# A change to a kernel

A Trainium2 kernel in raw Bass. Each change is traced through the code before it is run; then its result is given, and at the end why.

## The inputs

From the reference program:

~~~python
D_MODEL = 1024
BATCH = 1
SEQ = 256
DEPTH = 1
DEC_BATCH = 8
DEC_SEQ = 4
PAST_LEN = 2048
PAGE_SIZE = 128
POOL_WINDOWS = (2, 4, 8, 16)
POOL_GROUPS = 4
POOL_GROUP_DIM = D_MODEL // 8
D_POOL = POOL_GROUPS * POOL_GROUP_DIM
POOL_BUF = 16 - 1
RET_HEADS = 4
RET_DK = D_MODEL // 8
RET_DV = D_MODEL // 4
D_RET_K = RET_HEADS * RET_DK
D_RET_V = RET_HEADS * RET_DV
RET_CHUNK = 128
ROPE_BASE = 10000.0
IN_WIDTHS = (D_POOL, D_RET_K, D_RET_K, D_RET_V, D_RET_V, D_MODEL, D_MODEL)
D_IN = D_POOL + 2 * D_RET_K + 2 * D_RET_V + 2 * D_MODEL
N_EXPERTS = 64
TOP_K = 8
N_GROUPS = 8
TOPK_GROUPS = 4
D_EXPERT = D_MODEL // 4
ROUTED_SCALE = 2.5
N_MOD = 6
EPS = 1e-6
kernel_name = "hybrid_pool_retention_moe_decode_step"
_drawn_inputs = setup_inputs
def setup_inputs(seed: int = 0) -> dict:
    key = jax.random.key(seed)
    ks = jax.random.split(key, 32)
    nrm = jax.random.normal
    f32 = jnp.float32
    inp = {
        "x_prompt": nrm(ks[0], (BATCH, SEQ, D_MODEL), f32),
        "x_sample": nrm(ks[1], (DEC_BATCH, DEC_SEQ, D_MODEL), f32),
        "c_prompt": nrm(ks[2], (BATCH, D_MODEL), f32),
        "c_sample": nrm(ks[3], (DEC_BATCH, D_MODEL), f32),
        "state_pool": nrm(ks[4], (DEPTH, DEC_BATCH, POOL_BUF, D_POOL), f32),
        "state_ret": 0.5 * nrm(ks[5], (DEPTH, DEC_BATCH, RET_HEADS, RET_DK, RET_DV), f32),
        "w_ada": 0.5 * D_MODEL ** -0.5 * nrm(ks[6], (DEPTH, D_MODEL, N_MOD * D_MODEL), f32),
        "b_ada": 0.01 * nrm(ks[7], (DEPTH, N_MOD * D_MODEL), f32),
        "g_norm1": 1.0 + 0.01 * nrm(ks[8], (DEPTH, D_MODEL), f32),
        "w_in": D_MODEL ** -0.5 * nrm(ks[9], (DEPTH, D_MODEL, D_IN), f32),
        "w_pool_group": POOL_GROUP_DIM ** -0.5 * nrm(ks[10], (DEPTH, POOL_GROUPS, POOL_GROUP_DIM, POOL_GROUP_DIM), f32),
        "pool_scale": 1.0 + 0.1 * nrm(ks[11], (DEPTH, D_POOL), f32),
        "w_branch_pool": D_POOL ** -0.5 * nrm(ks[12], (DEPTH, D_POOL, D_MODEL), f32),
        "w_branch_ret": D_RET_V ** -0.5 * nrm(ks[13], (DEPTH, D_RET_V, D_MODEL), f32),
        "w_out": D_MODEL ** -0.5 * nrm(ks[14], (DEPTH, D_MODEL, D_MODEL), f32),
        "g_norm2": 1.0 + 0.01 * nrm(ks[15], (DEPTH, D_MODEL), f32),
        "w_router": D_MODEL ** -0.5 * nrm(ks[16], (DEPTH, D_MODEL, N_EXPERTS), f32),
        "b_router": 0.01 * nrm(ks[17], (DEPTH, N_EXPERTS), f32),
        "w_exp_gate": D_MODEL ** -0.5 * nrm(ks[18], (DEPTH, N_EXPERTS, D_MODEL, D_EXPERT), f32),
        "w_exp_up": D_MODEL ** -0.5 * nrm(ks[19], (DEPTH, N_EXPERTS, D_MODEL, D_EXPERT), f32),
        "w_exp_down": D_EXPERT ** -0.5 * nrm(ks[20], (DEPTH, N_EXPERTS, D_EXPERT, D_MODEL), f32),
        "w_sh_gate": D_MODEL ** -0.5 * nrm(ks[21], (DEPTH, D_MODEL, D_EXPERT), f32),
        "w_sh_up": D_MODEL ** -0.5 * nrm(ks[22], (DEPTH, D_MODEL, D_EXPERT), f32),
        "w_sh_down": D_EXPERT ** -0.5 * nrm(ks[23], (DEPTH, D_EXPERT, D_MODEL), f32),
        "g_final": 1.0 + 0.01 * nrm(ks[24], (D_MODEL,), f32),
    }
    return inp
def setup_inputs(seed=0):
    import zlib
    import numpy as np
    out = dict(_drawn_inputs(seed))
    spreads = {}
    factors = {}
    for name, (base, spread) in spreads.items():
        noise = np.random.default_rng([zlib.crc32(name.encode()), seed]).standard_normal(out[name].shape)
        drawn = base * np.exp(spread * noise) if base else spread * noise
        out[name] = __import__('jax').numpy.asarray(drawn.astype(out[name].dtype))
    for name, factor in factors.items():
        out[name] = (out[name] * factor).astype(out[name].dtype)
    return out
~~~

## The kernel

This version passes the check below. Parts that the changes do not touch are left out, as marked.

~~~python
from contextlib import ExitStack
import numpy as np
import concourse.bass as bass
from concourse import mybir
ALU = mybir.AluOpType
ACT = mybir.ActivationFunctionType
F32 = mybir.dt.float32
F32R = mybir.dt.float32r
I32 = mybir.dt.int32
AX_X = mybir.AxisListType.X
P = 128
D = 1024
KD = D // P
SEQ, DEC_B, DEC_L = 256, 8, 4
NS = DEC_B * DEC_L
T = SEQ + NS
TOK = [(0, P), (P, P), (SEQ, NS)]
PAST = 2048
WINDOWS = (2, 4, 8, 16)
PB = 15
G = 4
DV = 256
CHUNK = 128
NMOD = 6
NSEQ = 1 + DEC_B
E = 64
NG, EG = 8, 8
DE = 256
SCALE_OUT = 2.5
EPS = 1e-6
BC = 512
RING = 3
LOW = -1e30
C_ID, C_SWAP, C_ONES = 0, P, 2 * P
C_COS = 3 * P
C_SIN = C_COS + T
C_INTRA = C_SIN + T
C_QDEC = C_INTRA + G * P
C_INTRAS = C_QDEC + G * (CHUNK + NS)
C_ICNT = C_INTRAS + G * NS
C_KDEC = C_ICNT + G * 16
C_KDECS = C_KDEC + G
C_ROWB = C_KDECS + G
C_UP = C_ROWB + DEC_B
C_SLOT = C_UP + P
C_ENUM = C_SLOT + 64
C_OVER = C_ENUM + 1
C_FULL = C_OVER + 40
C_QUAD = C_FULL + 4
C_TWO = C_QUAD + 9
NC_COLS = C_TWO + 64
C = 64
KEY0 = 1000.0
MAX_OVER = 36
NCH = E + 40
MIN_Q, MAX_Q = E // 4, (E + MAX_OVER) // 4
Z_U, Z_Q, Z_K, Z_G, Z_A, Z_B = 0, 4, 8, 12, 20, 28
NZ = 36
V_ADA, V_G1, V_G2, V_GF, V_PS = 0, 48, 56, 64, 72
NV = 76
def log_decays():
    f = np.float32
    return np.log(f(1.0) - np.power(f(2.0), f(-5.0) - np.arange(G, dtype=f))).astype(f)
def shape_constants():
# ... lines 65 to 70 left out
    pos = np.concatenate([np.arange(SEQ), np.tile(PAST + np.arange(DEC_L), DEC_B)]).astype(f)
# ... lines 72 to 96 left out
    c[:, C_TWO:C_TWO + C] = np.tile(np.eye(C), (2, 1))
    return c.astype(np.float32)
def bcast(ap, at, n):
    wide = ap.unsqueeze(at)
    shape = list(wide.shape)
    shape[at] = n
    return wide.broadcast_to(shape)
def build(nc, consts, x_prompt, x_sample, c_prompt, c_sample, state_pool, state_ret, w_ada, b_ada, g_norm1,
# ... lines 105 to 110 left out
    with ExitStack() as ctx:
        def sb(name, shape):
            return ctx.enter_context(nc.sbuf_tensor(name, shape, F32))
        def sb_r(name, shape):
            return ctx.enter_context(nc.sbuf_tensor(name, shape, F32R))
        def sem(name):
            return ctx.enter_context(nc.semaphore(name))
        xT = sb("xT", [P, KD, T])
        hT = sb("hT", [P, KD, T])
        cst = sb("cst", [P, NC_COLS])
        modT = sb("modT", [P, NMOD * KD, NSEQ])
        vecT = sb("vecT", [P, NV])
        cT = sb("cT", [P, KD, NSEQ])
        gs = sb("gs", [P, KD, NSEQ])
        rstd = sb("rstd", [P, T])
        wpg = sb("wpg", [P, G, P])
        wrt = sb("wrt", [P, KD, E])
# ... lines 128 to 130 left out
        def mb(name, shape):
            return mixer.enter_context(nc.sbuf_tensor(name, shape, F32))
        ring = mb("ring", [P, RING, KD * BC])
        split = ExitStack()
        t_hi, t_lo = ([split.enter_context(nc.sbuf_tensor(f"t_{name}{j}", [P, KD, P], F32R)) for j in range(4)]
                      for name in ("hi", "lo"))
        x_hi = split.enter_context(nc.sbuf_tensor("x_hi", [P, KD, T], F32R))
        x_lo = split.enter_context(nc.sbuf_tensor("x_lo", [P, KD, T], F32R))
        split.close()
        S = mb("S", [P, G, DEC_B, DV])
        scratch = mb("scratch", [P, 5100])
        v = mb("v", [P, 3, D])
        zT = mb("zT", [P, NZ, T])
        SP0 = mb("SP0", [P, G, DV])
# ... lines 145 to 150 left out
        PC = 4 * 2 * DE
# ... lines 152 to 177 left out
        ids = ctx.enter_context(nc.sbuf_tensor("ids", [1, NCH], I32))
        nquads = ctx.enter_context(nc.sbuf_tensor("nquads", [1, 1], I32))
        routing = ExitStack()
        rwork = routing.enter_context(nc.sbuf_tensor("rwork", [P, 1800], F32))
# ... lines 182 to 187 left out
        ident = cst[:, C_ID:C_ID + P]
        swap = cst[:, C_SWAP:C_SWAP + P]
        ones = cst[:, C_ONES:C_ONES + P]
        xin = scratch[:, 0:3 * D].rearrange("p (t d) -> p t d", t=3)
        vrow = scratch[:, 3072:3072 + P]
        crow = scratch[0:NSEQ, 3200:3200 + D]
        prow = sT[:, :, :].rearrange("p u t -> p (u t)")[0:DEC_B * PB, 0:G * P]
        LP, LS = SEQ + PB, DEC_L + PB
        PW = G * LP + G * DEC_B * LS
        extp = scratch[:, 0:G * LP].rearrange("p (g l) -> p g l", g=G)
        exts = scratch[:, G * LP:PW].rearrange("p (g b l) -> p g b l", g=G, b=DEC_B)
        sumA = scratch[:, PW:2 * PW]
        sumB = scratch[:, 2 * PW:3 * PW]
        assert 3 * PW <= 5100
        arow = SP0[0:NSEQ, :, :].rearrange("p h e -> p (h e)").rearrange("p (u c) -> p u c", u=2)
        kblk = scratch[0:NS, 0:DEC_B * G * P].rearrange("p (b n) -> p b n", b=DEC_B)
        ktoks = sT[:, :, :].rearrange("p u t -> p (u t)")[0:NS, 0:G * P]
        bank = [ctx.enter_context(nc.psum_tensor(f"bank{i}", [P, 512], F32)) for i in range(8)]
# ... lines 206 to 208 left out
            def __init__(self):
                self.n = 0
            def take(self, k=1):
                a = self.n
                self.n += k
                return a if k == 1 else range(a, a + k)
        def bk(ringno, n):
            return ringno * 4 + n % 4
        def fill_wait(pe, r, n, more=0):
            if isinstance(more, int) and n + 4 * more < 4:
                return
            pe.wait_ge(free[bk(r, n)], n // 4 + more)
        def read_wait(eng, r, n, more=0):
            eng.wait_ge(ready[bk(r, n)], n // 4 + 1 + more)
        def drain_wait(eng, r, n, more=0):
            eng.wait_ge(free[bk(r, n)], n // 4 + 1 + more)
        Z, Y = Tiles(), Tiles()
        z_x = Z.take(KD)
        z_vec = Z.take()
        z_n1 = Z.take()
        z_ara = Z.take(4)
        y_moda = Y.take()
        z_vt = Z.take(8)
        z_uqk = Z.take(12)
        z_swap = Z.take(8)
        z_v = Z.take(6)
        z_pool = Z.take()
        z_tail = Z.take(2)
        z_kt = Z.take(3)
        z_fm = Z.take(24)
        z_arb = Z.take(8)
        y_modb = Y.take()
        z_pg = Z.take(4)
        y_sc, y_s0, y_s1, y_ss, y_hn, z_o = [], [], [], [], [], []
        for h in range(G + 1):
# ... lines 244 to 257 left out
        Z_END, Y_END = Z.n, Y.n
        mready = [sem(f"mready{i}") for i in range(8)]
        mfree = [sem(f"mfree{i}") for i in range(8)]
        M = Tiles()
# ... lines 262 to 274 left out
        M_TURN = 32
# ... lines 276 to 291 left out
        def m_fill_wait(pe, n, more=0):
            if n >= 8:
                pe.wait_ge(mfree[n % 8], n // 8 + more)
        def m_read_wait(eng, n, more=0):
            eng.wait_ge(mready[n % 8], n // 8 + 1 + more)
        def m_drain_wait(eng, n, more=0):
            eng.wait_ge(mfree[n % 8], n // 8 + 1 + more)
        ld = {k: sem(f"loaded_{k}") for k in ("consts", "x", "small", "pool", "state", "wpg", "router")}
        ring_in = [sem(f"ring_in{i}") for i in range(RING)]
        stored = sem("stored")
        S_ = {}
        for name in ("eps", "arow_t", "xT_sq", "h1", "rot", "qd_s", "pm", "kbl", "osq", "sig_ab", "silu_g",
                     "gated", "merged", "x1_sq", "h2", "router_set", "x2_sq", "yT", "gates_s", "yh_s", "sg_s", "xh_s", "xs_hi", "hh_s", "hl_s", "w_used", "y_staged",
                     "hi_done", "tile_hi", "tile_lo", "x_hi", "x_lo", "lo_done", "lo_pool",
                     "sel_s", "no_s", "chunks_s", "tables_s", "oh_s", "ohg_s", "zero_s"):
            S_[name] = sem(name)
        dve_chain = sem("dve_chain")
        N_ADA_A, N_UQK, N_V, N_FM, N_ADA_B = 4, 3, 2, 6, 8
# ... lines 310 to 312 left out
        n_adab = n_fm + N_FM
        n_bp = n_adab + N_ADA_B
        n_br = n_bp + 1
        n_wo = n_br + 2
        n_end = n_wo + 2
        last_fill = {n_bp: (0, z_a[-1])}
        last_fill.update({j: (0, z_ara[j]) for j in range(N_ADA_A)})
        last_fill.update({n_adab + j: (0, z_arb[j]) for j in range(N_ADA_B)})
        N_TILES = 4 * (N_V + N_UQK + N_FM)
        TILES_PER_TURN = 4 * RING
        def raw_tile(t):
            return wblk(N_ADA_A + t // 4)[:, :, t % 4 * P:(t % 4 + 1) * P]
        last_fill.update({n_br + j: (0, z_r[4 * j + 3]) for j in range(2)})
        last_fill.update({n_wo + j: (0, z_m[4 * j + 3]) for j in range(2)})
        def slot(n):
            return n % RING
        def wblk(n):
            return ring[:, slot(n), :].rearrange("p (k c) -> p k c", k=KD)
        def arrived(pe, n, more=0):
            pe.wait_ge(ring_in[slot(n)], 16 * (n // RING + 1) + more)
        def cols(w, c0):
            return w.rearrange("(k p) c -> p k c", p=P)[:, :, bass.ds(c0, BC)]
        win, wada = w_in[0], w_ada[0]
        raw_in = [sem(f"raw_in{j}") for j in range(4)]
        shared_in = [sem(f"shared_in{j}") for j in range(3)]
        loads = [16 if i % 6 >= 4 else 32 for i in range(12)]
        PER_TURN = sum(loads[i] for i in range(0, 12, 4))
        def piece_loaded(eng, i, q):
            v = (i // 12) * PER_TURN + sum(loads[j] for j in range(i % 4, i % 12 + 1, 4))
            eng.wait_ge(raw_in[i % 4], q * PER_TURN + v)
        def gate_up_rows(ap):
            return ap.rearrange("p (k f) -> p k f", k=4)
        def low_wait(eng, kind, s, q):
            if kind in (0, 4):
                eng.wait_ge(S_["lo_pool"], q * 4 + (2 * s + {0: 1, 4: 2}[kind]))
            else:
                eng.wait_ge(S_["lo_done"], q * 8 + (4 * s + {1: 1, 2: 2, 3: 3, 5: 4}[kind]))
        def by_chunk(ap):
            return ap.rearrange("p f (j s) -> p f j s", j=2)
        def down_rows(ap):
            return ap.rearrange("p (f d) -> p f d", f=2)
        rat = [0]
        def part(n):
            rat[0] += n
            return rwork[:, rat[0] - n:rat[0]]
        def by_token(n):
            return part(3 * n).rearrange("p (t e) -> p t e", t=3)
# ... lines 360 to 370 left out
        N_FRONT_STORES = 1 + 2 + 1 + G
        block = ctx.enter_context(nc.Block())
        def load_turns(eng):
            eng.wait_ge(S_["chunks_s"], 1)
            return eng.value_load(nquads[0:1, 0:1], min_val=MIN_Q, max_val=MAX_Q)
        @block.sync
        def _(sp):
# ... lines 378 to 380 left out
            sp.dma_start(crow[0:1, :], c_prompt).then_inc(ld["small"], 16)
            sp.dma_start(crow[1:NSEQ, :], c_sample).then_inc(ld["small"], 16)
            for row, src, n in ((V_ADA, b_ada, 48), (V_G1, g_norm1, 8), (V_G2, g_norm2, 8), (V_PS, pool_scale, 4)):
                sp.dma_start(vrow[row:row + n, :], src[0].rearrange("(r c) -> r c", c=P)).then_inc(ld["small"], 16)
            sp.dma_start(vrow[V_GF:V_GF + 8, :], g_final.rearrange("(r c) -> r c", c=P)).then_inc(ld["small"], 16)
            def used(n):
                if n in last_fill:
                    read_wait(sp, *last_fill[n])
                if N_ADA_A <= n <= n_adab:
                    sp.wait_ge(S_["tile_lo"], 4 * (n - N_ADA_A + 1))
            def stream(n, src):
                if n >= RING:
                    used(n - RING)
                sp.dma_start(wblk(n), src).then_inc(ring_in[slot(n)], 16)
            def load_gate_up(dst, wg, wu, half, arrive):
                for m, w in enumerate((wg, wu)):
                    sp.dma_start(gate_up_rows(dst)[:, :, m * DE:(m + 1) * DE], w[:, 4 * half:4 * half + 4, :])\
                      .then_inc(arrive, 16)
            def routed(e):
                return (w_exp_gate[0, bass.ds(e, 1)].rearrange("a (k p) f -> p (a k) f", p=P),
                        w_exp_up[0, bass.ds(e, 1)].rearrange("a (k p) f -> p (a k) f", p=P),
                        w_exp_down[0, bass.ds(e, 1)].rearrange("a (f p) d -> p (a f) d", p=P))
            for j in range(N_ADA_A):
                stream(j, cols(wada, BC * j))
            sp.dma_start(prow, state_pool[0].rearrange("b r c -> (b r) c")).then_inc(ld["pool"], 16)
            for j in range(N_V):
                stream(n_v + j, cols(win, BC * (N_UQK + j)))
# ... lines 408 to 410 left out
            sp.dma_start(wrt[:, :, :], w_router[0].rearrange("(k p) e -> p k e", p=P)).then_inc(ld["router"], 16)
            sp.dma_start(brow[:, :], bcast(b_router[0], 0, P)).then_inc(ld["router"], 16)
            for j in range(N_FM):
                stream(n_fm + j, cols(win, BC * (N_UQK + N_V + j)))
            sp.dma_start(new_pool_sample[0, :, 0:PB - DEC_L, :], state_pool[0, :, DEC_L:PB, :]).then_inc(stored, 16)
            for j in range(N_ADA_B):
# ... lines 417 to 419 left out
                    for h in range(G):
                        sp.dma_start(S[:, h, :, :], state_ret[0, :, h].rearrange("b d e -> d b e"))\
                          .then_inc(ld["state"], 16)
                stream(n_adab + j, cols(wada, BC * (N_ADA_A + j)))
            used(n_bp - RING)
            sp.dma_start(ring[:, slot(n_bp), :].rearrange("p (k c) -> p k c", k=G),
                         w_branch_pool[0].rearrange("(k p) c -> p k c", p=P)).then_inc(ring_in[slot(n_bp)], 16)
            for n in z_tail:
                drain_wait(sp, 0, n)
            sp.dma_start(new_pool_prompt[0, 0], ptail[0:PB, 0, :]).then_inc(stored, 16)
            sp.dma_start(new_pool_sample[0, :, PB - DEC_L:PB, :],
# ... lines 431 to 479 left out
        def _(pe):
            def done(ins, r, n):
                ins.then_inc(ready[bk(r, n)], 1)
            def out(r, n):
                return bank[bk(r, n)]
            def sums(r, n, rows, arrive=None):
                fill_wait(pe, r, n)
                for k, row in enumerate(rows):
                    if arrive is not None:
                        pe.wait_ge(arrive, k + 1)
                    last = pe.matmul(out(r, n)[:, 0:T], ones, row, start=(k == 0), stop=(k == len(rows) - 1))
                done(last, r, n)
            def ada(n0, z, y):
                fill_wait(pe, 1, y)
                def turn(j):
                    drain_wait(pe, 0, z[j])
                    for f in range(4):
                        c = (4 * j + f) * NSEQ
                        last = pe.transpose(out(1, y)[:, c:c + NSEQ], arow[:, j % 2, f * P:(f + 1) * P],
                                            ident[0:NSEQ, 0:NSEQ])
                    return last
                for j in range(len(z)):
                    arrived(pe, n0 + j)
                    fill_wait(pe, 0, z[j])
                    for k in range(KD):
                        last = pe.matmul(out(0, z[j])[0:NSEQ, :], cT[:, k, :], wblk(n0 + j)[:, k, :],
                                         start=(k == 0), stop=(k == KD - 1))
                    done(last, 0, z[j])
                    if j > 0:
                        turn(j - 1).then_inc(S_["arow_t"], 1)
                done(turn(len(z) - 1), 1, y)
            def feature_major(z0, w, srcT, kt=KD, nf=4, more=0):
                for f in range(nf):
                    fill_wait(pe, 0, z0 + f, more)
                    for k in range(kt):
                        last = pe.matmul(out(0, z0 + f)[:, 0:T], w[:, k, f * P:(f + 1) * P], srcT[:, k, :],
                                         start=(k == 0), stop=(k == kt - 1))
                    done(last, 0, z0 + f)
            pe.wait_ge(ld["consts"], 16)
            pe.wait_ge(ld["x"], 32)
            for k in range(KD):
                n = z_x[k]
                fill_wait(pe, 0, n)
                for t, (t0, w) in enumerate(TOK):
                    last = pe.transpose(out(0, n)[:, t0:t0 + w], xin[0:w, t, k * P:(k + 1) * P], ident[0:w, 0:w])
# ... lines 525 to 535 left out
            def projected(z, t, more=0):
                fill_wait(pe, 0, z, more)
                pe.wait_ge(S_["tile_lo"], t + 1 + more * 4)
                for k in range(KD):
                    if t == 0:
                        pe.wait_ge(S_["x_lo"], k + 1)
                    pe.matmul(out(0, z)[:, 0:T], t_hi[t % 4][:, k, :], x_hi[:, k, :], start=(k == 0), stop=False)
                    pe.matmul(out(0, z)[:, 0:T], t_hi[t % 4][:, k, :], x_lo[:, k, :], start=False, stop=False)
                    last = pe.matmul(out(0, z)[:, 0:T], t_lo[t % 4][:, k, :], x_hi[:, k, :], start=False,
                                     stop=(k == KD - 1))
                done(last, 0, z)
# ... lines 547 to 591 left out
            def scores(h):
                n = y_sc[h]
                fill_wait(pe, 1, n)
                for t, (t0, w) in enumerate(TOK):
                    last = pe.matmul(out(1, n)[0:w, t0:t0 + w], zT[:, Z_K + h, t0:t0 + w], zT[:, Z_Q + h, t0:t0 + w],
                                     start=True, stop=True)
                done(last, 1, n)
            def state_step(n, h, c):
                fill_wait(pe, 1, n)
                done(pe.matmul(out(1, n)[:, 0:DV], ktok[:, c, h * P:(h + 1) * P], v[:, c, h * DV:(h + 1) * DV],
                               start=True, stop=True), 1, n)
            def head_sums(h):
                pe.wait_ge(S_["osq"], h + 1)
                sums(1, y_hn[h], [hT[:, 4 + 2 * (h % 2) + et, :] for et in range(2)])
# ... lines 606 to 662 left out
            def filled(ins, n):
                ins.then_inc(mready[n % 8], 1)
            def mout(n):
                return bank[n % 8]
# ... lines 667 to 730 left out
            def gather(n, c, more=0):
                m_fill_wait(pe, n, more)
                for k in range(2):
                    f0 = (2 * c + k) * P
                    o = mout(n)[:, k * 4 * C:(k + 1) * 4 * C]
                    for t in range(2):
                        pe.matmul(o, xh[:, t, f0:f0 + P], oh[:, t, :], start=(t == 0), stop=False)
                        pe.matmul(o, xl[:, t, f0:f0 + P], oh[:, t, :], start=False, stop=False)
                    last = pe.matmul(o, xs[:, f0:f0 + P], oh[0:2 * NS, 2, :], start=False, stop=True)
                filled(last, n)
            def scatter(n0, buf, more=0):
                for k in range(KD):
                    m_fill_wait(pe, n0 + k, more)
                    pe.matmul(mout(n0 + k)[:, 0:T], yh[:, k * P:(k + 1) * P], pt[buf][:, :], start=True, stop=False)
                    filled(pe.matmul(mout(n0 + k)[:, 0:T], yl[:, k * P:(k + 1) * P], pt[buf][:, :],
                                     start=False, stop=True), n0 + k)
# ... lines 747 to 776 left out
                    def halves(j):
                        m_drain_wait(pe, m_gu[s][j], more)
                        for mf in range(4):
                            c0 = mf * 2 * C + j * C
                            last = pe.matmul(mout(m_b[s])[:, c0:c0 + C], gu[j][:, mf * P:(mf + 1) * P],
                                             cst[:, C_TWO:C_TWO + C], start=True, stop=True)
                        return last
# ... lines 784 to 839 left out
            def split_low(i, hi_count):
                pool.wait_ge(S_["hi_done"], hi_count)
                pool.tensor_tensor(w_lo[i % 4][:, :], raw[i % 4], w_hi[i % 4][:, :].bitcast(F32), ALU.subtract)\
                    .then_inc(S_["lo_pool"], 1)
# ... lines 844 to 855 left out
        def _(act):
            def copy(dst, src, **kw):
                return act.activation(dst, src, ACT.Copy, **kw)
            def src(r, n):
                return bank[bk(r, n)]
            def freed(ins, r, n):
                ins.then_inc(free[bk(r, n)], 1)
            def root(r, n, mean_of, dst):
                read_wait(act, r, n)
                act.wait_ge(S_["eps"], 1)
                freed(act.activation(dst, src(r, n)[:, 0:T], ACT.Sqrt, scale=1.0 / mean_of, bias=eps_col[:, 0:1]), r, n)
            def ada_rows(z, turned):
                for j, n in enumerate(z):
                    read_wait(act, 0, n)
                    if j >= 2:
                        act.wait_ge(S_["arow_t"], turned + j - 1)
                    freed(copy(arow[:, j % 2, :], src(0, n)[0:NSEQ, :]), 0, n)
            for k in range(KD):
                read_wait(act, 0, z_x[k])
                freed(copy(xT[:, k, :], src(0, z_x[k])[:, 0:T]), 0, z_x[k])
            root(0, z_n1, D, rstd[:, :])
            ada_rows(z_ara, 0)
            def tile_high(t, turn=0):
                if t % 4 == 0:
                    arrived(act, N_ADA_A + t // 4, turn * 16)
                copy(t_hi[t % 4][:, :, :], raw_tile(t)).then_inc(S_["tile_hi"], 1)
            for t in range(4):
                tile_high(t)
            for k in range(KD):
                act.wait_ge(S_["h1"], k + 1)
                copy(x_hi[:, k, :], hT[:, k, :]).then_inc(S_["x_hi"], 1)
            for t, n in enumerate([*z_vt, *z_uqk]):
                read_wait(act, 0, n)
# ... lines 889 to 904 left out
                    freed(copy(zT[:, bass.ds(i * 12 + (Z_G + j), 1), :].rearrange("p a t -> p (a t)"),
                               src(0, n)[:, 0:T]), 0, n)
                    tile_high(24 + j, i)
            ada_rows(z_arb, N_ADA_A - 1)
            for n in z_fm[-4:]:
                drain_wait(act, 0, n)
            act.activation(zT[:, Z_A:Z_A + 16, :], zT[:, Z_A:Z_A + 16, :], ACT.Sigmoid).then_inc(S_["sig_ab"], 1)
            act.activation(zT[:, Z_G:Z_G + 8, :], zT[:, Z_G:Z_G + 8, :], ACT.Silu).then_inc(S_["silu_g"], 1)
            for g in range(G):
                read_wait(act, 0, z_pg[g])
# ... lines 915 to 931 left out
            def msrc(n):
                return bank[n % 8]
            def mfreed(ins, n):
                ins.then_inc(mfree[n % 8], 1)
# ... lines 936 to 951 left out
            def split_high(i, q=None):
                if q is None:
                    act.wait_ge(raw_in[i], loads[i])
                else:
                    piece_loaded(act, i, q)
                copy(w_hi[i % 4][:, :], raw[i % 4]).then_inc(S_["hi_done"], 1)
            def slots_high(n, c, more=0):
                m_read_wait(act, n, more)
                copy(xsel[:, 2 * c:2 * c + 2, :, 0:C],
                     msrc(n)[:, :].rearrange("p (k j s) -> p k j s", k=2, j=4)).then_inc(S_["xs_hi"], 1)
# ... lines 962 to 970 left out
                    def gate_up_out(j):
                        n = m_gu[s][j]
                        m_read_wait(act, n, more)
                        mfreed(copy(gu[j][:, :], msrc(n)[:, :]), n)
# ... lines 975 to 1011 left out
        def _(dve):
            chain = [0]
            def link(ins):
                chain[0] += 1
                ins.then_inc(dve_chain, 1)
                dve.wait_ge(dve_chain, chain[0])
            def src(r, n):
                return bank[bk(r, n)]
            def freed(ins, r, n):
                ins.then_inc(free[bk(r, n)], 1)
            def toks(ap):
                return ap.rearrange("p k (b l) -> p k b l", b=DEC_B)
            def normed(sums_at):
                drain_wait(dve, *sums_at)
                link(dve.reciprocal(rstd[:, :], rstd[:, :]))
                link(dve.tensor_tensor(hT[:, :, :], xT[:, :, :], bcast(rstd[:, :], 1, KD), ALU.mult))
            def modulation_scale(g_at, scale):
                link(dve.scalar_tensor_tensor(gs[:, :, :], modT[:, scale:scale + KD, :], 1.0,
                                              bcast(vecT[:, g_at:g_at + KD], 2, NSEQ), ALU.add, ALU.mult))
            def modulate(shift, modulated):
                hs = toks(hT[:, :, SEQ:T])
                link(dve.tensor_tensor(hs, hs, bcast(gs[:, :, 1:NSEQ], 3, DEC_L), ALU.mult))
                dve.tensor_tensor(hs, hs, bcast(modT[:, shift:shift + KD, 1:NSEQ], 3, DEC_L), ALU.add)
                for k in range(KD):
                    dve.tensor_scalar(hT[:, k, 0:SEQ], hT[:, k, 0:SEQ], gs[:, k, 0:1], modT[:, shift + k, 0:1],
                                      ALU.mult, ALU.add).then_inc(modulated, 1)
            def mod_rows(y, j0, count):
                read_wait(dve, 1, y)
                freed(dve.tensor_tensor(modT[:, j0:j0 + count, :],
                                        src(1, y)[:, 0:count * NSEQ].rearrange("p (j s) -> p j s", s=NSEQ),
                                        bcast(vecT[:, V_ADA + j0:V_ADA + j0 + count], 2, NSEQ), ALU.add), 1, y)
            dve.memset(eps_col[:, :], EPS).then_inc(S_["eps"], 1)
            for k in range(KD):
                drain_wait(dve, 0, z_x[k])
                dve.tensor_tensor(zT[:, k, :], xT[:, k, :], xT[:, k, :], ALU.mult).then_inc(S_["xT_sq"], 1)
            read_wait(dve, 0, z_vec)
            link(dve.tensor_copy(vecT[:, :], src(0, z_vec)[:, 0:NV]))
            freed(dve.tensor_copy(cT[:, :, :], src(0, z_vec)[:, P:P + KD * NSEQ].rearrange("p (k s) -> p k s", s=NSEQ)),
                  0, z_vec)
            normed((0, z_n1))
            mod_rows(y_moda, 0, 2 * KD)
            drain_wait(dve, 1, y_moda)
            modulation_scale(V_G1, KD)
            modulate(0, S_["h1"])
            for k in range(KD):
                dve.wait_ge(S_["x_hi"], k + 1)
                dve.tensor_tensor(x_lo[:, k, :], hT[:, k, :], x_hi[:, k, :].bitcast(F32), ALU.subtract)\
                   .then_inc(S_["x_lo"], 1)
            rt = qd[:, :, :].rearrange("p h c -> p (h c)")
            for j in range(8):
# ... lines 1062 to 1064 left out
                freed(dve.tensor_tensor(rt[:, T:2 * T], src(0, z_swap[j])[:, 0:T], cst[:, C_SIN:C_SIN + T], ALU.mult),
                      0, z_swap[j])
                drain_wait(dve, 0, z_swap[j])
                dve.tensor_tensor(q, rt[:, 0:T], rt[:, T:2 * T], ALU.add).then_inc(S_["rot"], 1)
                dve.wait_ge(S_["rot"], j + 1)
            for h in range(G):
                w = C_QDEC + h * (CHUNK + NS)
# ... lines 1072 to 1107 left out
            for g in range(G):
# ... lines 1109 to 1116 left out
                dve.scalar_tensor_tensor(us, ss_[:, g, :, PB:LS], 1.0 / WINDOWS[g], us, ALU.mult, ALU.subtract)\
                   .then_inc(S_["pm"], 1)
            dve.wait_ge(S_["pm"], G)
            for b in range(DEC_B):
                last = dve.tensor_scalar(kblk[:, b, :], ktoks, cst[0:NS, C_ROWB + b:C_ROWB + b + 1], None, ALU.mult)
            last.then_inc(S_["kbl"], 1)
            mod_rows(y_modb, 2 * KD, 4 * KD)
            drain_wait(dve, 1, y_modb)
            def masked(h):
                n = y_sc[h]
                read_wait(dve, 1, n)
                dve.tensor_tensor(sT[:, h % 2, 0:SEQ].rearrange("p (c q) -> p c q", c=2),
                                  src(1, n)[:, 0:SEQ].rearrange("p (c q) -> p c q", c=2),
                                  bcast(cst[:, C_INTRA + h * P:C_INTRA + (h + 1) * P], 1, 2), ALU.mult)
                freed(dve.tensor_tensor(sT[0:NS, h % 2, SEQ:T], src(1, n)[0:NS, SEQ:T],
                                        cst[0:NS, C_INTRAS + h * NS:C_INTRAS + (h + 1) * NS], ALU.mult), 1, n)
                read_wait(dve, 1, y_s0[h])
                freed(dve.tensor_copy(SP0[:, h, :], src(1, y_s0[h])[:, 0:DV]), 1, y_s0[h])
            def under_gate(h):
                dve.wait_ge(S_["silu_g"], 1)
                drain_wait(dve, 1, y_hn[h])
                u = zT[:, Z_U + h, :]
                link(dve.reciprocal(u, u))
                gg = zT[:, Z_G + 2 * h:Z_G + 2 * h + 2, :]
                link(dve.tensor_tensor(gg, gg, bcast(u, 1, 2), ALU.mult))
                for et in range(2):
                    o = zT[:, (Z_Q, Z_K)[et] + h, :]
                    g_ = zT[:, Z_G + 2 * h + et, :]
                    last = dve.tensor_tensor(g_, g_, o, ALU.mult)
                last.then_inc(S_["gated"], 1)
# ... lines 1147 to 1170 left out
            for j in range(KD):
# ... lines 1172 to 1174 left out
                drain_wait(dve, 0, z_r[j])
                drain_wait(dve, 0, z_a[j])
                dve.tensor_tensor(zT[:, Z_A + j, :], zT[:, Z_A + j, :], b, ALU.add).then_inc(S_["merged"], 1)
            def residual(z, k, gate, last_sem):
                read_wait(dve, 0, z)
                m = src(0, z)
                tmp = zT[:, 8 + k, SEQ:T]
                dve.scalar_tensor_tensor(xT[:, k, 0:SEQ], m[:, 0:SEQ], modT[:, gate + k, 0:1], xT[:, k, 0:SEQ],
                                         ALU.mult, ALU.add)
                freed(dve.tensor_tensor(tmp.rearrange("p (b l) -> p b l", b=DEC_B),
                                        m[:, SEQ:T].rearrange("p (b l) -> p b l", b=DEC_B),
                                        bcast(modT[:, gate + k, 1:NSEQ], 2, DEC_L), ALU.mult), 0, z)
                drain_wait(dve, 0, z)
                link(dve.tensor_tensor(xT[:, k, SEQ:T], xT[:, k, SEQ:T], tmp, ALU.add))
                dve.tensor_tensor(zT[:, k, :], xT[:, k, :], xT[:, k, :], ALU.mult).then_inc(last_sem, 1)
            for k in range(KD):
                residual(z_m[k], k, 2 * KD, S_["x1_sq"])
            modulation_scale(V_G2, 4 * KD)
            normed((1, y_n2))
            modulate(3 * KD, S_["h2"])
            dve.wait_ge(stored, 16 * N_FRONT_STORES)
            dve.memset(sc_s[:, :, :], 0.5).then_inc(S_["router_set"], 1)
            dve.memset(pt[1][:, :].bitcast(F32), 0.0)
# ... lines 1198 to 1237 left out
            def msrc(n):
                return bank[n % 8]
            def mfreed(ins, n):
                ins.then_inc(mfree[n % 8], 1)
# ... lines 1242 to 1301 left out
            def slots(chunk, before):
                if before is not None:
                    dve.wait_ge(S_["ohg_s"], before)
                four = keyc[:, :, bass.ds(chunk, 4)]
                row = bcast(bcast(cst[:, C_SLOT:C_SLOT + C], 1, 4), 1, 3)
                dve.tensor_tensor(oh[:, :, :].rearrange("p t (j s) -> p t j s", j=4), row, bcast(four, 3, C),
                                  ALU.is_equal).then_inc(S_["oh_s"], 1)
            def gated_slots(chunk, pair, count):
                dve.wait_ge(S_["oh_s"], count)
                two = gatec[:, :, bass.ds(chunk, 2)]
                ones_ = oh[:, :, pair * 2 * C:(pair + 1) * 2 * C].bitcast(F32)
                dve.tensor_tensor(ohg[:, :, :].rearrange("p t (j s) -> p t j s", j=2),
                                  ones_.rearrange("p t (j s) -> p t j s", j=2), bcast(two, 3, C),
                                  ALU.mult).then_inc(S_["ohg_s"], 1)
            def split_low(i, hi_count):
                dve.wait_ge(S_["hi_done"], hi_count)
                dve.tensor_tensor(w_lo[i % 4][:, :], raw[i % 4], w_hi[i % 4][:, :].bitcast(F32), ALU.subtract)\
                   .then_inc(S_["lo_done"], 1)
            def slots_low(n, c, count):
                dve.wait_ge(S_["xs_hi"], count)
                x = xsel[:, 2 * c:2 * c + 2, :, :]
                mfreed(dve.tensor_tensor(x[:, :, :, C:2 * C], msrc(n)[:, :].rearrange("p (k j s) -> p k j s", k=2, j=4),
                                         x[:, :, :, 0:C].bitcast(F32), ALU.subtract), n)
            def add_up(n0, more=0, ks=range(KD)):
                for k in ks:
                    m_read_wait(dve, n0 + k, more)
                    mfreed(dve.tensor_tensor(acc[:, k, :], acc[:, k, :], msrc(n0 + k)[:, 0:T], ALU.add), n0 + k)
# ... lines 1329 to 1345 left out
                    def multiply():
                        dve.wait_ge(S_["sg_s"], q * 2 + (s + 1))
                        mfreed(dve.tensor_tensor(hid.rearrange("p f s -> p (f s)"), sg.rearrange("p f s -> p (f s)"),
                                                 msrc(m_b[s])[:, 4 * C:8 * C], ALU.mult), m_b[s])
                    def hidden_low():
                        dve.wait_ge(S_["hh_s"], q * 2 + (s + 1))
                        dve.tensor_tensor(by_chunk(hr[:, :, 1, :])[:, :, :, 0:C], by_chunk(hid),
                                          by_chunk(hr[:, :, 0, :])[:, :, :, 0:C].bitcast(F32), ALU.subtract)\
                           .then_inc(S_["hl_s"], 1)
                    def by_slots():
                        m_read_wait(dve, m_t[s], more)
                        dve.tensor_reduce(gslot[s][:, :], msrc(m_t[s])[:, 0:T], AX_X, ALU.add)
                        mfreed(dve.tensor_scalar(pt[s][:, :], msrc(m_t[s])[:, 0:T], 0.0, None, ALU.is_gt), m_t[s])
                    def next_gated():
                        gated_slots(q * 4 + (2 * s + 2), 1 - s, q + (s + 1))
# ... lines 1361 to 1401 left out
_INS = ["x_prompt", "x_sample", "c_prompt", "c_sample", "state_pool", "state_ret", "w_ada", "b_ada", "g_norm1",
        "w_in", "w_pool_group", "pool_scale", "w_branch_pool", "w_branch_ret", "w_out", "g_norm2", "w_router",
        "b_router", "w_exp_gate", "w_exp_up", "w_exp_down", "w_sh_gate", "w_sh_up", "w_sh_down", "g_final"]
_OUTS = [(1, SEQ, D), (DEC_B, DEC_L, D), (1, 1, PB, 512), (1, 1, G, P, DV), (1, DEC_B, PB, 512), (1, DEC_B, G, P, DV)]
def kernel(**inputs):
# ... lines 1407 to 1410 left out
    args = [nc.dram_tensor("consts", arrays["consts"].shape, F32, kind="ExternalInput").ap()]
    for name in _INS:
        arrays[f"in_{name}"] = np.ascontiguousarray(inputs[name])
        args.append(nc.dram_tensor(f"in_{name}", arrays[f"in_{name}"].shape, F32, kind="ExternalInput").ap())
    for i, shape in enumerate(_OUTS):
        args.append(nc.dram_tensor(f"out_{i}", shape, F32, kind="ExternalOutput").ap())
# ... lines 1417 to 1420 left out
~~~

## The check

Each version is built for the chip and then run in the instruction-level simulator with its race detector on. The run must end, and the outputs must be finite and agree with the reference within bounds. A version can fail by a data race, a semaphore race, a deadlock, NaN or inf, wrong values, a read of memory that it has not written, or a refusal by the build. The simulator fills memory that was never written with NaN and refuses most reads of bytes that still belong to an earlier tile. The race detector takes semaphore waits and drains, with what follows from them, as order. Queue order serves between TensorE's matmuls and transposes, except in the row-tile case below; on another engine it does not order a compute instruction's write after an earlier compute instruction's read, whatever the distance. It also counts as data races, when nothing orders them, two engines on one PSUM bank and 32-partition quadrant, reads included; two matmuls from different row tiles of one tiling mode into one bank and quadrant; and two Pool instructions in which different Q7 cores both read or both write the same 16 partitions, the cores being counted from each operand's start partition. A wait on an engine's compute instruction covers its earlier compute instructions. Most reads of SBUF or PSUM bytes last written under another tensor's name are refused, padding included.

## Change 1, to the kernel above

~~~diff
--- before.py
+++ after.py
@@ -23,6 +23,8 @@
 CHUNK = 128
 NMOD = 6
 NSEQ = 1 + DEC_B
+CQ = 32
+AC = 4 * 512
 E = 64
 NG, EG = 8, 8
 DE = 256
@@ -120,8 +122,7 @@
         cst = sb("cst", [P, NC_COLS])
         modT = sb("modT", [P, NMOD * KD, NSEQ])
         vecT = sb("vecT", [P, NV])
-        cT = sb("cT", [P, KD, NSEQ])
-        gs = sb("gs", [P, KD, NSEQ])
+        cT = sb("cT", [P, KD, CQ])
         rstd = sb("rstd", [P, T])
         wpg = sb("wpg", [P, G, P])
         wrt = sb("wrt", [P, KD, E])
@@ -189,6 +190,8 @@
         swap = cst[:, C_SWAP:C_SWAP + P]
         ones = cst[:, C_ONES:C_ONES + P]
         xin = scratch[:, 0:3 * D].rearrange("p (t d) -> p t d", t=3)
+        gs2 = cT[:, :, 0:NSEQ]
+        gs1 = scratch[:, 4620:4620 + KD * NSEQ].rearrange("p (k s) -> p k s", k=KD)
         vrow = scratch[:, 3072:3072 + P]
         crow = scratch[0:NSEQ, 3200:3200 + D]
         prow = sT[:, :, :].rearrange("p u t -> p (u t)")[0:DEC_B * PB, 0:G * P]
@@ -199,7 +202,7 @@
         sumA = scratch[:, PW:2 * PW]
         sumB = scratch[:, 2 * PW:3 * PW]
         assert 3 * PW <= 5100
-        arow = SP0[0:NSEQ, :, :].rearrange("p h e -> p (h e)").rearrange("p (u c) -> p u c", u=2)
+        arow = SP0[:, :, :].rearrange("p h e -> p (h e)").rearrange("p (u c) -> p u c", u=2)
         kblk = scratch[0:NS, 0:DEC_B * G * P].rearrange("p (b n) -> p b n", b=DEC_B)
         ktoks = sT[:, :, :].rearrange("p u t -> p (u t)")[0:NS, 0:G * P]
         bank = [ctx.enter_context(nc.psum_tensor(f"bank{i}", [P, 512], F32)) for i in range(8)]
@@ -226,8 +229,8 @@
         z_x = Z.take(KD)
         z_vec = Z.take()
         z_n1 = Z.take()
-        z_ara = Z.take(4)
-        y_moda = Y.take()
+        z_ara = [Z.take()]
+        y_moda = [Y.take()]
         z_vt = Z.take(8)
         z_uqk = Z.take(12)
         z_swap = Z.take(8)
@@ -236,8 +239,8 @@
         z_tail = Z.take(2)
         z_kt = Z.take(3)
         z_fm = Z.take(24)
-        z_arb = Z.take(8)
-        y_modb = Y.take()
+        z_arb = list(Z.take(2))
+        y_modb = list(Y.take(2))
         z_pg = Z.take(4)
         y_sc, y_s0, y_s1, y_ss, y_hn, z_o = [], [], [], [], [], []
         for h in range(G + 1):
@@ -300,7 +303,7 @@
         ring_in = [sem(f"ring_in{i}") for i in range(RING)]
         stored = sem("stored")
         S_ = {}
-        for name in ("eps", "arow_t", "xT_sq", "h1", "rot", "qd_s", "pm", "kbl", "osq", "sig_ab", "silu_g",
+        for name in ("eps", "ada_used", "xT_sq", "h1", "rot", "qd_s", "pm", "kbl", "osq", "sig_ab", "silu_g",
                      "gated", "merged", "x1_sq", "h2", "router_set", "x2_sq", "yT", "gates_s", "yh_s", "sg_s", "xh_s", "xs_hi", "hh_s", "hl_s", "w_used", "y_staged",
                      "hi_done", "tile_hi", "tile_lo", "x_hi", "x_lo", "lo_done", "lo_pool",
                      "sel_s", "no_s", "chunks_s", "tables_s", "oh_s", "ohg_s", "zero_s"):
@@ -316,8 +319,9 @@
         n_wo = n_br + 2
         n_end = n_wo + 2
         last_fill = {n_bp: (0, z_a[-1])}
-        last_fill.update({j: (0, z_ara[j]) for j in range(N_ADA_A)})
-        last_fill.update({n_adab + j: (0, z_arb[j]) for j in range(N_ADA_B)})
+        last_fill.update({3: (0, z_ara[0]), n_adab + 3: (0, z_arb[0]), n_adab + 7: (0, z_arb[1])})
+        ada_count = {j: j + 1 for j in range(3)}
+        ada_count.update({n_adab + 4 * g + j: 3 + 3 * g + j + 1 for g in range(2) for j in range(3)})
         N_TILES = 4 * (N_V + N_UQK + N_FM)
         TILES_PER_TURN = 4 * RING
         def raw_tile(t):
@@ -330,6 +334,10 @@
             return ring[:, slot(n), :].rearrange("p (k c) -> p k c", k=KD)
         def arrived(pe, n, more=0):
             pe.wait_ge(ring_in[slot(n)], 16 * (n // RING + 1) + more)
+        def slabs(n):
+            return ring[:, slot(n), :].rearrange("p (k c) -> p k c", k=2)
+        def ada_slabs(g, j):
+            return wada.rearrange("(k p) c -> p k c", p=P)[:, 2 * j:2 * j + 2, bass.ds(AC * g, AC)]
         def cols(w, c0):
             return w.rearrange("(k p) c -> p k c", p=P)[:, :, bass.ds(c0, BC)]
         win, wada = w_in[0], w_ada[0]
@@ -386,12 +394,15 @@
             def used(n):
                 if n in last_fill:
                     read_wait(sp, *last_fill[n])
+                if n in ada_count:
+                    sp.wait_ge(S_["ada_used"], ada_count[n])
                 if N_ADA_A <= n <= n_adab:
                     sp.wait_ge(S_["tile_lo"], 4 * (n - N_ADA_A + 1))
             def stream(n, src):
                 if n >= RING:
                     used(n - RING)
-                sp.dma_start(wblk(n), src).then_inc(ring_in[slot(n)], 16)
+                sp.dma_start(slabs(n) if n < N_ADA_A or n_adab <= n < n_bp else wblk(n), src)\
+                  .then_inc(ring_in[slot(n)], 16)
             def load_gate_up(dst, wg, wu, half, arrive):
                 for m, w in enumerate((wg, wu)):
                     sp.dma_start(gate_up_rows(dst)[:, :, m * DE:(m + 1) * DE], w[:, 4 * half:4 * half + 4, :])\
@@ -401,7 +412,7 @@
                         w_exp_up[0, bass.ds(e, 1)].rearrange("a (k p) f -> p (a k) f", p=P),
                         w_exp_down[0, bass.ds(e, 1)].rearrange("a (f p) d -> p (a f) d", p=P))
             for j in range(N_ADA_A):
-                stream(j, cols(wada, BC * j))
+                stream(j, ada_slabs(0, j))
             sp.dma_start(prow, state_pool[0].rearrange("b r c -> (b r) c")).then_inc(ld["pool"], 16)
             for j in range(N_V):
                 stream(n_v + j, cols(win, BC * (N_UQK + j)))
@@ -420,7 +431,7 @@
                     for h in range(G):
                         sp.dma_start(S[:, h, :, :], state_ret[0, :, h].rearrange("b d e -> d b e"))\
                           .then_inc(ld["state"], 16)
-                stream(n_adab + j, cols(wada, BC * (N_ADA_A + j)))
+                stream(n_adab + j, ada_slabs(1 + j // 4, j % 4))
             used(n_bp - RING)
             sp.dma_start(ring[:, slot(n_bp), :].rearrange("p (k c) -> p k c", k=G),
                          w_branch_pool[0].rearrange("(k p) c -> p k c", p=P)).then_inc(ring_in[slot(n_bp)], 16)
@@ -490,24 +501,28 @@
                     last = pe.matmul(out(r, n)[:, 0:T], ones, row, start=(k == 0), stop=(k == len(rows) - 1))
                 done(last, r, n)
             def ada(n0, z, y):
-                fill_wait(pe, 1, y)
-                def turn(j):
-                    drain_wait(pe, 0, z[j])
+                def turn(g):
+                    fill_wait(pe, 1, y[g])
+                    drain_wait(pe, 0, z[g])
                     for f in range(4):
-                        c = (4 * j + f) * NSEQ
-                        last = pe.transpose(out(1, y)[:, c:c + NSEQ], arow[:, j % 2, f * P:(f + 1) * P],
-                                            ident[0:NSEQ, 0:NSEQ])
-                    return last
-                for j in range(len(z)):
-                    arrived(pe, n0 + j)
-                    fill_wait(pe, 0, z[j])
-                    for k in range(KD):
-                        last = pe.matmul(out(0, z[j])[0:NSEQ, :], cT[:, k, :], wblk(n0 + j)[:, k, :],
-                                         start=(k == 0), stop=(k == KD - 1))
-                    done(last, 0, z[j])
-                    if j > 0:
-                        turn(j - 1).then_inc(S_["arow_t"], 1)
-                done(turn(len(z) - 1), 1, y)
+                        last = pe.transpose(out(1, y[g])[:, f * P:(f + 1) * P], arow[:, g, f * P:(f + 1) * P], ident)
+                    done(last, 1, y[g])
+                for g in range(len(z)):
+                    fill_wait(pe, 0, z[g])
+                    for j in range(4):
+                        n = n0 + 4 * g + j
+                        arrived(pe, n)
+                        for kk in range(2):
+                            k = 2 * j + kk
+                            for c in range(4):
+                                last = pe.matmul(out(0, z[g])[c * CQ:(c + 1) * CQ, :], cT[:, k, :],
+                                                 slabs(n)[:, kk, c * BC:(c + 1) * BC], start=(k == 0), stop=(k == KD - 1))
+                        if j < 3:
+                            last.then_inc(S_["ada_used"], 1)
+                    done(last, 0, z[g])
+                    if g > 0:
+                        turn(g - 1)
+                turn(len(z) - 1)
             def feature_major(z0, w, srcT, kt=KD, nf=4, more=0):
                 for f in range(nf):
                     fill_wait(pe, 0, z0 + f, more)
@@ -864,17 +879,15 @@
                 read_wait(act, r, n)
                 act.wait_ge(S_["eps"], 1)
                 freed(act.activation(dst, src(r, n)[:, 0:T], ACT.Sqrt, scale=1.0 / mean_of, bias=eps_col[:, 0:1]), r, n)
-            def ada_rows(z, turned):
-                for j, n in enumerate(z):
+            def ada_rows(z):
+                for g, n in enumerate(z):
                     read_wait(act, 0, n)
-                    if j >= 2:
-                        act.wait_ge(S_["arow_t"], turned + j - 1)
-                    freed(copy(arow[:, j % 2, :], src(0, n)[0:NSEQ, :]), 0, n)
+                    freed(copy(arow[:, g, :], src(0, n)[:, :]), 0, n)
             for k in range(KD):
                 read_wait(act, 0, z_x[k])
                 freed(copy(xT[:, k, :], src(0, z_x[k])[:, 0:T]), 0, z_x[k])
             root(0, z_n1, D, rstd[:, :])
-            ada_rows(z_ara, 0)
+            ada_rows(z_ara)
             def tile_high(t, turn=0):
                 if t % 4 == 0:
                     arrived(act, N_ADA_A + t // 4, turn * 16)
@@ -905,7 +918,7 @@
                     freed(copy(zT[:, bass.ds(i * 12 + (Z_G + j), 1), :].rearrange("p a t -> p (a t)"),
                                src(0, n)[:, 0:T]), 0, n)
                     tile_high(24 + j, i)
-            ada_rows(z_arb, N_ADA_A - 1)
+            ada_rows(z_arb)
             for n in z_fm[-4:]:
                 drain_wait(act, 0, n)
             act.activation(zT[:, Z_A:Z_A + 16, :], zT[:, Z_A:Z_A + 16, :], ACT.Sigmoid).then_inc(S_["sig_ab"], 1)
@@ -1025,34 +1038,38 @@
                 drain_wait(dve, *sums_at)
                 link(dve.reciprocal(rstd[:, :], rstd[:, :]))
                 link(dve.tensor_tensor(hT[:, :, :], xT[:, :, :], bcast(rstd[:, :], 1, KD), ALU.mult))
-            def modulation_scale(g_at, scale):
+            def modulation_scale(gs, g_at, scale):
                 link(dve.scalar_tensor_tensor(gs[:, :, :], modT[:, scale:scale + KD, :], 1.0,
                                               bcast(vecT[:, g_at:g_at + KD], 2, NSEQ), ALU.add, ALU.mult))
-            def modulate(shift, modulated):
+            def modulate(gs, shift, modulated):
                 hs = toks(hT[:, :, SEQ:T])
                 link(dve.tensor_tensor(hs, hs, bcast(gs[:, :, 1:NSEQ], 3, DEC_L), ALU.mult))
                 dve.tensor_tensor(hs, hs, bcast(modT[:, shift:shift + KD, 1:NSEQ], 3, DEC_L), ALU.add)
                 for k in range(KD):
                     dve.tensor_scalar(hT[:, k, 0:SEQ], hT[:, k, 0:SEQ], gs[:, k, 0:1], modT[:, shift + k, 0:1],
                                       ALU.mult, ALU.add).then_inc(modulated, 1)
-            def mod_rows(y, j0, count):
+            def mod_rows(y, g):
                 read_wait(dve, 1, y)
-                freed(dve.tensor_tensor(modT[:, j0:j0 + count, :],
-                                        src(1, y)[:, 0:count * NSEQ].rearrange("p (j s) -> p j s", s=NSEQ),
-                                        bcast(vecT[:, V_ADA + j0:V_ADA + j0 + count], 2, NSEQ), ALU.add), 1, y)
+                by_block = lambda ap: ap.rearrange("p (c f) s -> p c f s", c=4)
+                rows = slice(16 * g, 16 * g + 16)
+                freed(dve.tensor_tensor(by_block(modT[:, rows, :]),
+                                        src(1, y)[:, :].rearrange("p (f c s) -> p c f s", f=4, c=4)[:, :, :, 0:NSEQ],
+                                        by_block(bcast(vecT[:, V_ADA + 16 * g:V_ADA + 16 * g + 16], 2, NSEQ)),
+                                        ALU.add), 1, y)
             dve.memset(eps_col[:, :], EPS).then_inc(S_["eps"], 1)
+            dve.memset(cT[:, :, NSEQ:CQ], 0.0)
             for k in range(KD):
                 drain_wait(dve, 0, z_x[k])
                 dve.tensor_tensor(zT[:, k, :], xT[:, k, :], xT[:, k, :], ALU.mult).then_inc(S_["xT_sq"], 1)
             read_wait(dve, 0, z_vec)
             link(dve.tensor_copy(vecT[:, :], src(0, z_vec)[:, 0:NV]))
-            freed(dve.tensor_copy(cT[:, :, :], src(0, z_vec)[:, P:P + KD * NSEQ].rearrange("p (k s) -> p k s", s=NSEQ)),
+            freed(dve.tensor_copy(cT[:, :, 0:NSEQ], src(0, z_vec)[:, P:P + KD * NSEQ].rearrange("p (k s) -> p k s", s=NSEQ)),
                   0, z_vec)
             normed((0, z_n1))
-            mod_rows(y_moda, 0, 2 * KD)
-            drain_wait(dve, 1, y_moda)
-            modulation_scale(V_G1, KD)
-            modulate(0, S_["h1"])
+            mod_rows(y_moda[0], 0)
+            drain_wait(dve, 1, y_moda[0])
+            modulation_scale(gs1, V_G1, KD)
+            modulate(gs1, 0, S_["h1"])
             for k in range(KD):
                 dve.wait_ge(S_["x_hi"], k + 1)
                 dve.tensor_tensor(x_lo[:, k, :], hT[:, k, :], x_hi[:, k, :].bitcast(F32), ALU.subtract)\
@@ -1120,8 +1137,10 @@
             for b in range(DEC_B):
                 last = dve.tensor_scalar(kblk[:, b, :], ktoks, cst[0:NS, C_ROWB + b:C_ROWB + b + 1], None, ALU.mult)
             last.then_inc(S_["kbl"], 1)
-            mod_rows(y_modb, 2 * KD, 4 * KD)
-            drain_wait(dve, 1, y_modb)
+            for g in range(2):
+                mod_rows(y_modb[g], 1 + g)
+            for g in range(2):
+                drain_wait(dve, 1, y_modb[g])
             def masked(h):
                 n = y_sc[h]
                 read_wait(dve, 1, n)
@@ -1189,9 +1208,9 @@
                 dve.tensor_tensor(zT[:, k, :], xT[:, k, :], xT[:, k, :], ALU.mult).then_inc(last_sem, 1)
             for k in range(KD):
                 residual(z_m[k], k, 2 * KD, S_["x1_sq"])
-            modulation_scale(V_G2, 4 * KD)
+            modulation_scale(gs2, V_G2, 4 * KD)
             normed((1, y_n2))
-            modulate(3 * KD, S_["h2"])
+            modulate(gs2, 3 * KD, S_["h2"])
             dve.wait_ge(stored, 16 * N_FRONT_STORES)
             dve.memset(sc_s[:, :, :], 0.5).then_inc(S_["router_set"], 1)
             dve.memset(pt[1][:, :].bitcast(F32), 0.0)
~~~

### Trace

1. Hunks, in order.
- Constants `CQ = 32`, `AC = 2048`.
- `cT` grows to [P, 8, 32]; tensor `gs` goes.
- `gs2` becomes a view of `cT`, and `gs1` a view of `scratch` at 4620:4692.
- `arow` spans all 128 partitions of `SP0`, in two halves of 512.
- `z_ara` is 1 tile, `z_arb` 2, `y_moda` 1, `y_modb` 2.
- Semaphore `arow_t` becomes `ada_used`.
- `last_fill` keeps fill 3 of each group of four; `ada_count` covers the other three.
- `slabs`/`ada_slabs`: an ada ring fill is now two k-rows × 2048 columns.
- SP: `used`, `stream` and the two ada streams.
- PE: `ada` has four 32-column outputs per k and 128×128 transposes.
- ACT: `ada_rows` copies whole banks.
- DVE: `modulation_scale`/`modulate` take `gs`; `mod_rows` has a new layout; `cT` padding is memset; call sites follow.

2. Ring fills. `slabs(n)` is 2 × 2048 = 4096 elements, exactly KD·BC, so a slot is fully written. `ada_slabs(g, j)` brings k rows 2j, 2j+1 and columns 2048g to 2048g+2047. In PE, `k = 2 * j + kk`: j=0 gives 0,1; j=2 gives 4,5; j=3 gives 6,7. Every k is met once per group, and `slabs(n)[:, kk, c*BC:(c+1)*BC]` matches it.

3. Can the SP hang, with RING=3 and four fills per group? Stream 3 calls `used(0)`, which waits `ada_used` ≥ 1; PE increments after j=0, whose `arrived` needs only fill 0. Streams 4 and 5 need counts 2 and 3. Stream 6 calls `used(3)`, the `ready` of `z_ara[0]`. In group B, n_adab = 4+11 = 15: fills 15,16,17 map to 4,5,6; fill 18 to `z_arb[0]`; 19,20,21 to 7,8,9; fill 22 to `z_arb[1]`. PE gives 3 increments per group, 9 in all, from one queue in order. The counts agree. Fill 15 also keeps its `tile_lo` wait, which the diff leaves alone.

4. Matmul legality. The stationary operand `cT[:, k, :]` is 128×32; outputs start at partitions 0, 32, 64, 96, with N=512, one bank. Would four `start` flags in one bank destroy each other? The Trainium skill's PSUM page says the zero region is the bank × the quadrants written, and each c owns one quadrant, so accumulation over k=0..7 survives. All four use the full row span, so no row tiles differ. `done` rides on the last matmul, and the tensor engine page has matmuls completing in program order.

5. Padding. Are columns 9..31 of `cT` written before PE reads? `dve.memset(cT[:, :, NSEQ:CQ], 0.0)` precedes the `cT` copy that carries `freed(..., 0, z_vec)`. A wait on that `free` covers the memset too. PE's wait for it before the first `ada` lies in left-out lines, so this is not confirmed here; the copy itself needs the same wait. Rows 9..31 of each quadrant then come out as zeros, finite, and all 128 rows of the bank are defined when ACT copies them.

6. `arow` reuse. Group A writes half 0; group B writes halves 0 and 1. ACT's write of half 0 for B follows `read_wait(act, 0, z_arb[0])`, set by PE matmuls issued after A's transposes, and PE completes them in order. Half 1 is written once. `masked` later writes `SP0` after `mod_rows` has waited for both `y_modb` tiles, which follow the transposes. The removed `arow_t` waits are therefore replaced by these.

7. `gs1` bytes. Stacked in `split`: `t_hi`+`t_lo` = 32,768 bytes, then `x_hi` and `x_lo` 9,216 each, 51,200 in total. Over them, `S` takes 32,768, so `scratch` begins where `x_hi` does; `x_lo` ends at scratch element 4608 if allocation is sequential. `gs1` starts at 4620, beyond it, and beyond `crow`'s 4224. Does `sumB` (3384 to 5076) overwrite it while it is read? Before that DVE waits `x_hi` to 8; ACT raised those after `h1` reached 8, on the last `modulate` read. That orders the later write.

8. `gs2`. `modulation_scale(gs2, V_G2, ...)` writes `cT` long after DVE waited on `y_modb[1]`, which follows PE's last `cT` read. No race.

9. Layout through the transposes. Bank row c·32+s, column x holds ada column 2048g + 512c + x for sequence s. ACT copies this to `arow[:, g, :]`. `turn` transposes columns f·128 to f·128+127 into `out(1, y[g])[:, f*P:(f+1)*P]`. So the free position f·128 + c·32 + s, at partition p, holds column 2048g + 512c + 128f + p, which is modulation row 16g + 4c + f.

10. Does `mod_rows` put it in that row? The output is `by_block(modT[:, rows, :])`, rearranged `p (c f) s -> p c f s` with c=4: index (a, b) is row 16g + 4a + b. The bias uses the same view, so index (a, b) is bias row 16g + 4a + b. The PSUM operand is `"p (f c s) -> p f c s"`, sliced to 0:NSEQ: index (a, b) is position 128a + 32b + s, meaning f=a, c=b, modulation row 16g + 4b + a. The dimension order is f, c where the others are c, f. Both are 4, so shapes [P, 4, 4, 9] agree and nothing refuses it.

11. By hand, g=0: (0,0) goes to row 0 from row 0, right. (0,1) goes to row 1 from c=1, f=0, which is row 4. (1,0) goes to row 4 from row 1. (3,2) goes to row 14 from row 11. (3,3) is right. Twelve of each sixteen rows carry another block's product, with the proper bias added. Row 2 (shift) gets row 8 (scale). Could a later line undo it? `modulation_scale` reads `modT[:, scale:scale + KD, :]` and `modulate` reads `shift + k` in natural order; `residual` reads `gate + k` likewise. None swaps c and f.

12. Size of the error. `w_ada` is drawn with 0.5·D^-0.5 and c is standard normal, so modulation entries are about 0.5 in spread. Swapping unrelated entries shifts h by order one in twelve of sixteen blocks, feeding the pool and retention states and both outputs. It stays finite.

13. Remaining: `mod_rows` has three free dimensions per operand and one PSUM input, which is legal. `y_modb[0]` and `[1]` occupy successive banks; each is filled after `fill_wait` and released by `freed`. Later tiles only shift in numbering.

14. Weighing: synchronisation and memory reuse close on the printed lines. The swapped (f, c) order in `mod_rows` is certain on every schedule and raises no error of its own. The forecast is a completed run whose outputs disagree with the reference.

Verdict before the run: it gives wrong values (chance of passing: 4 in 100).

### Result

The version passed the check. It also gave the right result on a Trainium2 chip.

## Why change 1 passed

A near version failed with a data race:

~~~text
RaceCondition: Single-core race (core 0)
WRITE(x_lo) without proper synchronization with prior op READ(scratch) which is DVE instruction #26, but this WRITE is only synchronized with DVE instructions through #25.
Prior Instruction I-3281 : DVE TensorScalarPtr out=[dt.float32@hT_set+2016:[[2304, 128], [1, 256]]] in=[dt.float32@hT_set+2016:[[2304, 128], [1, 256]], dt.float32@scratch_set+4287:[[5100, 128], [1, 1]], dt.float32@modT_set+63:[[432, 128], [1, 1]]] op0=AluOpType.mult reverse0=False op1=AluOpType.add reverse1=False apply_transpose=False is_tensor_scalar_addr=False is_scalar_tensor_tensor=False is_tensor_tensor_scan=False negate_second_output=False  update:S[h1]++1
[cut]
~~~

From that version to this one:

~~~diff
--- before.py
+++ after.py
@@ -191,5 +191,6 @@
         ones = cst[:, C_ONES:C_ONES + P]
         xin = scratch[:, 0:3 * D].rearrange("p (t d) -> p t d", t=3)
-        gs = scratch[:, 4224:4224 + KD * NSEQ].rearrange("p (k s) -> p k s", k=KD)
+        gs2 = cT[:, :, 0:NSEQ]
+        gs1 = scratch[:, 4620:4620 + KD * NSEQ].rearrange("p (k s) -> p k s", k=KD)
         vrow = scratch[:, 3072:3072 + P]
         crow = scratch[0:NSEQ, 3200:3200 + D]
@@ -1038,8 +1039,8 @@
                 link(dve.reciprocal(rstd[:, :], rstd[:, :]))
                 link(dve.tensor_tensor(hT[:, :, :], xT[:, :, :], bcast(rstd[:, :], 1, KD), ALU.mult))
-            def modulation_scale(g_at, scale):
+            def modulation_scale(gs, g_at, scale):
                 link(dve.scalar_tensor_tensor(gs[:, :, :], modT[:, scale:scale + KD, :], 1.0,
                                               bcast(vecT[:, g_at:g_at + KD], 2, NSEQ), ALU.add, ALU.mult))
-            def modulate(shift, modulated):
+            def modulate(gs, shift, modulated):
                 hs = toks(hT[:, :, SEQ:T])
                 link(dve.tensor_tensor(hs, hs, bcast(gs[:, :, 1:NSEQ], 3, DEC_L), ALU.mult))
@@ -1068,6 +1069,6 @@
             mod_rows(y_moda[0], 0)
             drain_wait(dve, 1, y_moda[0])
-            modulation_scale(V_G1, KD)
-            modulate(0, S_["h1"])
+            modulation_scale(gs1, V_G1, KD)
+            modulate(gs1, 0, S_["h1"])
             for k in range(KD):
                 dve.wait_ge(S_["x_hi"], k + 1)
@@ -1208,7 +1209,7 @@
             for k in range(KD):
                 residual(z_m[k], k, 2 * KD, S_["x1_sq"])
-            modulation_scale(V_G2, 4 * KD)
+            modulation_scale(gs2, V_G2, 4 * KD)
             normed((1, y_n2))
-            modulate(3 * KD, S_["h2"])
+            modulate(gs2, 3 * KD, S_["h2"])
             dve.wait_ge(stored, 16 * N_FRONT_STORES)
             dve.memset(sc_s[:, :, :], 0.5).then_inc(S_["router_set"], 1)
~~~

The easiest place to break was the scale block read by `modulate` while `x_lo` is being written over the same bytes. By the printed allocation order, `t_hi` and `t_lo` take 8192 elements per partition, as does `S`. If allocation is sequential, `scratch` begins with `x_hi`, and `x_lo` covers scratch elements 2304 to 4607.

The near version put `gs` at 4224. Its message names `scratch_set+4287` = 4224 + 63, the k=7 scale, with `hT_set+2016` = 7·288. The DVE then writes `x_lo[:, k, :]` after `dve.wait_ge(S_["x_hi"], k + 1)`, which covers only `h1` ≥ k+1. Block k=6 spans 4032 to 4319, contains 4287, and is ordered only through the k=6 read: hence "through #25" against read #26. That k=6 is the writing block is likely; the message does not give its index.

`gs1 = scratch[:, 4620:4620 + KD * NSEQ]` starts past 4607, so no `x_lo` block reaches it. The later `sumB` writes, 3384 to 5075, are in left-out lines; if the DVE makes them, they follow its wait for `x_hi` = 8. The rule is the stated checker's: queue order on the DVE does not order a write after an earlier read. In the kernel before the change, `gs` was a tensor of its own.

The trace in hindsight. Step 10 went wrong, and steps 11, 12 and 14 rest on it. It took `by_block`'s result as c, f against the PSUM view `"p (f c s) -> p f c s"` and declared twelve of sixteen rows swapped. The simulator and chip results rule that pairing out: a swap in every group would spoil the modulation at once.

Step 9's mapping, position f·128 + c·32 + s to row 16g + 4c + f, stands. It requires `by_block` and the PSUM view to present c and f in one order: in the order f, c, (0,1) is row 4 on both sides and (1,0) is row 1; in the order c, f, (0,1) is row 1 on both sides and (1,0) is row 4.

Step 7 was right: it found the `x_lo` limit of 4608 and closed `gs1`. It was only outweighed by the mistaken finding.

To carry over. When a small tensor is moved into scratch that aliases another buffer, place it against every block of that buffer and check that each wait covers the last read, not only the read of the same k. Before reporting a swapped layout, reread both sides of each rearrange pattern and map one off-diagonal index through all operands.
